# A change to a kernel

A Trainium2 kernel in raw Bass. Each change is traced through the code before it is run; then its result is given, and at the end why.

## The inputs

From the reference program:

~~~python
D_MODEL = 1024
BATCH = 1
SEQ = 512
DEPTH = 1
GRID_W = 64
CTX_LEN = 256
EPS = 1e-6
NA_HEADS = 8
HEAD_DIM = 64
NA_WIDTH = NA_HEADS * HEAD_DIM
NA_ROWS = 8
NA_COLS = 16
ROPE_THETA = 10000.0
SSD_HEADS = 8
SSD_HEAD_DIM = 64
SSD_WIDTH = SSD_HEADS * SSD_HEAD_DIM
SSD_GROUPS = 2
SSD_STATE = 128
SSD_CONV = 3
SSD_CHUNK = 128
GN = SSD_GROUPS * SSD_STATE
XBC_WIDTH = SSD_WIDTH + 2 * GN
MIX_WIDTH = NA_WIDTH + SSD_WIDTH
IN_WIDTH = 3 * NA_WIDTH + SSD_WIDTH + XBC_WIDTH + 2 * SSD_HEADS
D_FF = 2816
FFN_CONV = 3
DEPTH_2 = 2
N_META = 16
ATT_BLOCK = 128
ATT_HEADS = 16
ATT_HEAD_DIM = 64
DN_HEADS = 8
DN_HEAD_DIM = 128
DN_CONV = 4
DN_CHUNK = 64
FFN_DIM = 2816
N_ATTN_LAYERS = (DEPTH_2 + 1) // 2
N_DN_LAYERS = DEPTH_2 // 2
ATT_HD = ATT_HEADS * ATT_HEAD_DIM
DN_HD = DN_HEADS * DN_HEAD_DIM
ATT_IN = 4 * ATT_HD + ATT_HEADS
DN_IN = 4 * DN_HD + 2 * DN_HEADS
NEG = -1e30
_drawn_inputs = setup_inputs
def setup_inputs(seed=0):
    out = dict(first_inputs(seed))
    for name, value in second_inputs(seed + 1).items():
        if name != "x":
            out[name + "_2"] = value
    return out
def setup_inputs(seed=0):
    import zlib
    import numpy as np
    out = dict(_drawn_inputs(seed))
    spreads = {}
    factors = {'rpb': 3.511, 'ssd_conv_b': 7.49, 'ssd_d': 4.266, 'ffn_conv_b': 8.0}
    for name, (base, spread) in spreads.items():
        noise = np.random.default_rng([zlib.crc32(name.encode()), seed]).standard_normal(out[name].shape)
        drawn = base * np.exp(spread * noise) if base else spread * noise
        out[name] = __import__('jax').numpy.asarray(drawn.astype(out[name].dtype))
    for name, factor in factors.items():
        out[name] = (out[name] * factor).astype(out[name].dtype)
    return out
~~~

## The kernel

This version passes the check below. Parts that the changes do not touch are left out, as marked.

~~~python
from collections import deque, namedtuple
from contextlib import ExitStack
import numpy as np
import concourse.bass as bass
from concourse import mybir
F = mybir.dt.float32
R = mybir.dt.float32r
ALU = mybir.AluOpType
ACT = mybir.ActivationFunctionType
AX = mybir.AxisListType
D = 1024
KD = D // 128
S = 512
# ... lines 14 to 18 left out
NF = FF // 128
# ... lines 20 to 52 left out
class Signals:
# ... lines 54 to 58 left out
    def mark(self, sem, *event):
        self.count[sem] += 1
        self.value[(sem, *event)] = self.count[sem]
    def at(self, sem, *event):
        return self.value[(sem, *event)]
    def up(self, sem, *event):
        self.sent[sem] += 1
        assert self.value[(sem, *event)] >= self.sent[sem], (sem, event)
        return self.handles[sem]
# ... lines 68 to 70 left out
    def up(self):
        self.n += 1
        return self.sem
# ... lines 74 to 76 left out
    def wait_ge(self, sem, value):
        if self.met.get(sem.name, 0) < value:
            self.eng.wait_ge(sem, value)
            self.met[sem.name] = value
# ... lines 81 to 89 left out
def program(nc, io):
    ctx = ExitStack()
    with ctx:
        handles = {n: ctx.enter_context(nc.semaphore(n)) for n in SEMS}
        sig = Signals(handles)
        at, up = sig.at, sig.up
# ... lines 96 to 101 left out
        MUL, ADD, SUB = ALU.mult, ALU.add, ALU.subtract
# ... lines 103 to 110 left out
        def put(kind, *ix, banks=0, of=4, use=None):
            plan.append((kind, *ix))
            if use:
                banks_at[(kind, *ix)] = use
            elif banks:
                banks_at[(kind, *ix)] = [next_bank(rings[of]) for _ in range(banks)]
            for name in SIGNALS.get(kind, "").split():
                sem, _, tag = name.partition("/")
                sig.mark(sem, kind, *ix, *([tag] if tag else []))
# ... lines 120 to 200 left out
        ENDS = {1: ("ao", 0, 4), 2: ("down2", 2, 4), 3: ("do", 1, 4), 4: ("down3", 2, 3)}
# ... lines 202 to 265 left out
        state = {"load": 0, "raw": 0, "cut": 0}
# ... lines 267 to 289 left out
        def flush(before=1 << 30, now=1 << 30, spare=0):
# ... lines 291 to 324 left out
        def taken(j, then, ended=False, keep=1):
# ... lines 326 to 331 left out
            for sem in read_by(j):
                sig.mark(sem, "take", j)
# ... lines 334 to 438 left out
        def root_of(n, src, ready, scale, dst, hold=(), sums=True):
# ... lines 440 to 450 left out
        def put_spread(u, use=None):
# ... lines 452 to 455 left out
            if n > 512:
                sig.mark("rstd_d", "spread", u)
# ... lines 458 to 462 left out
        def norm_tensor(pe, w, held, free):
            def sums_(u):
                n, src, ready, _, _, _, _ = norms[u]
# ... lines 466 to 485 left out
            def busy(q, part, n):
                b, = bank("busy", q, part, n)
                held(b)
                for _ in range(n):
# ... lines 490 to 492 left out
        def norm_scalar(ac, w):
            def square(q, c):
                n, acc, src, ready, _, hold = squares[q]
# ... lines 496 to 506 left out
            def roots_(u):
                n, src, ready, scale, _, _, sums = norms[u]
# ... lines 509 to 517 left out
                ac.activation(x[0:tn, 0:cols], src[0:tn, 0:cols], ACT.Sqrt, scale=scale,
                              bias=eps[0:tn, 0:1]).then_inc(up("rooted", "roots", u), 1)
            def spread(u):
                n, _, _, _, dst, hold, _ = norms[u]
# ... lines 522 to 528 left out
        def adding(eng, w, name):
            def square(q, c):
                n, acc, _, _, adders, _ = squares[q]
# ... lines 532 to 536 left out
                i, _ = sqb_at["square", q, c]
                eng.tensor_tensor(acc, acc, sqb[i][:, 0:n], ADD).then_inc(up(name, "square", q, c), 1)
            return square
        def norm_vector(dv, w):
# ... lines 541 to 545 left out
            def spread(u):
                n, _, _, _, dst, hold, _ = norms[u]
# ... lines 548 to 644 left out
        dts = sbt(s1, "dts", [128, 6, 16])
# ... lines 646 to 683 left out
        for i in range(7):
            put("turn_x", i, banks=2, of=8)
            if i < 6:
                sig.mark("squared", "turn_x", i)
# ... lines 688 to 731 left out
        def front_sync(sp, w):
            def begin():
                sp.dma_start(cst[:, :], io["cst"]).then_inc(s.cst_in, 16)
                sp.dma_start(vec[:, :], io["vec"]).then_inc(s.vec_in, 16)
                for i, (src, n, _, _) in enumerate(comes):
# ... lines 737 to 792 left out
        def front_scalar(ac, w):
            def turn_x(i):
                _, n, dst, t0 = comes[i]
# ... lines 796 to 818 left out
            def norm1(c, x):
                a, n, g = (0, S, 0) if x == "x" else (S, CT, 1)
                i, _ = sqb_at["norm1", c, x]
                w.wait_ge(s.normed, at("normed", "norm1", c, x))
                ac.activation(hh[:, c, a:a + n], sqb[i][:, 0:n], ACT.Identity, bias=mod[:, c, g:g + 1],
                              scale=1.0).then_inc(up("hi_set", "norm1", c, x), 1)
            return {"turn_x": turn_x, "silu_c": silu_c, "ada_mm": ada_mm, "norm1": norm1}
        def front_vector(dv, w, st):
# ... lines 827 to 852 left out
            def low1(c, x):
                a, n, g = (0, S, 0) if x == "x" else (S, CT, 1)
                i, _ = sqb_at["norm1", c, x]
# ... lines 856 to 877 left out
        def front_gpsimd(po, w, st):
            def mod_(n):
# ... lines 880 to 884 left out
                po.tensor_tensor(x[:, :, :], x[:, :, :], cs[:, :, 0].unsqueeze(2).broadcast_to([128, KD, 128]),
                                 MUL).then_inc(st.up(), 1)
                w.wait_ge(st.sem, st.n)
                po.tensor_tensor(x[:, 0:4, :], x[:, 0:4, :], x[:, 4:8, :], ADD).then_inc(st.up(), 1)
                w.wait_ge(st.sem, st.n)
                po.tensor_tensor(x[:, 0:2, :], x[:, 0:2, :], x[:, 2:4, :], ADD).then_inc(st.up(), 1)
# ... lines 891 to 893 left out
                po.tensor_tensor(part[n % 3][:, :], x[:, 0, :], x[:, 1, :],
# ... lines 895 to 924 left out
        SIGNALS.update({
# ... lines 926 to 929 left out
            "steps1": "act_fn scaled",
            "rates1": "multiplied/cum scaled/neg scaled/pos multiplied/tot scaled/raw exped/cd exped/we scaled/we",
            "zero_pads": "scaled", "conv": "conved", "silu_x": "act_fn", "silu_z": "act_fn",
# ... lines 933 to 941 left out
        def na_order():
# ... lines 943 to 954 left out
            put("rates1", banks=2)
# ... lines 956 to 968 left out
        put("steps1")
# ... lines 970 to 997 left out
        def first_tensor(pe, w, held, free):
# ... lines 999 to 1022 left out
            def na_scores(u):
                m, j = divmod(u, 4)
# ... lines 1025 to 1045 left out
            def na_values(u):
                m, j = divmod(u, 4)
# ... lines 1048 to 1093 left out
        def first_scalar(ac, w):
# ... lines 1095 to 1127 left out
            def silu_x(g):
                y = xbc[:, 4 * g:4 * g + 4, :]
                w.wait_ge(s.conved, at("conved", "conv", 4 * g + 3))
                ac.activation(y, y, ACT.Silu).then_inc(up("act_fn", "silu_x", g), 1)
            def silu_z():
                w.wait_ge(s.took_a, at("took_a", "take", end_of("z") - 1))
                ac.activation(zs[:, 0, :], zs[:, 0, :], ACT.Silu).then_inc(up("act_fn", "silu_z"), 1)
# ... lines 1135 to 1157 left out
            def na_values(u):
                m, j = divmod(u, 4)
# ... lines 1160 to 1167 left out
        def first_vector(dv, w, st):
# ... lines 1169 to 1189 left out
            def softplus_(i):
                if i == 0:
# ... lines 1192 to 1195 left out
                    softplus_end(dv, w, st, dts[:, :, :].rearrange("p c h -> p (c h)"), x, a, b, c, ("softplus", 0),
# ... lines 1197 to 1228 left out
            def na_values(u):
                m, j = divmod(u, 4)
# ... lines 1231 to 1233 left out
                dv.tensor_tensor(o, o, ps[b][:, 0:128], MUL).then_inc(up("scaled", "na_values", u), 1)
            return {"rope": rope, "dt_turn": dt_turn, "softplus": softplus_, "zero_pads": zero_pads, "conv": conv,
                    "na_scores": na_scores, "na_turn": na_turn, "na_values": na_values}
        def first_gpsimd(po, w, st):
            def na_scores(u):
                m, j = divmod(u, 4)
# ... lines 1240 to 1242 left out
                for e in range(2):
                    if u >= 2:
                        w.wait_ge(s.maxed, at("maxed", "na_scores", u - 2, str(e)))
                    ins = po.tensor_tensor(bias[:, 2 * (u % 2) + e, :], rel[:, e, x0:x0 + 256], mask[:, j, :], ADD)
# ... lines 1247 to 1254 left out
        xtm = rows_of(kT).rearrange("p (c n) -> p c n", n=512)
# ... lines 1256 to 1258 left out
        x1 = [qT[:, 2 * i:2 * i + 2, :] for i in range(2)]
        cumc = sbt(sb_, "cumc", [128, 6, 16])
        ncum = sbt(sb_, "ncum", [128, 6, 16])
        wend = sbt(sb_, "wend", [128, 6, 16])
# ... lines 1263 to 1271 left out
        xw = Ms
        TOK = [128 * i for i in range(4)] + [S + 1, S + 129]
        ORDERS = [[4, 5, 0, 1, 2, 3], [5, 4, 3, 2, 1, 0]]
        TRI = ["upper", "lower"]
        STATES = [(d, ORDERS[d][n], n == 0) for n in range(5) for d in range(2)]
        sa = ExitStack()
        fhh = sbt(sa, "fhh", [128, KD, S], R)
        fhl = sbt(sa, "fhl", [128, KD, S], R)
        fh = sbt(sa, "fh", [128, 8, S], R)
        fl = sbt(sa, "fl", [128, 8, S], R)
        gp = [sbt(sa, f"gp{i}", [128, S + 2]) for i in range(2)]
        gy = [sbt(sa, f"gy{i}", [128, S]) for i in range(2)]
        sa.close()
        operand["wo"], operand["up1"], operand["down1"] = (mh, ml), (fhh, fhl), (fh, fl)
        SIGNALS.update({
            "mix": "hi_set lo_pool",
# ... lines 1288 to 1300 stand in the diff
                put(kind, u)
        for turned, ks in (((4, 5), (0, 1)), ((0,), (2, 3)), ((3,), (4, 5)), ((1, 2), (6, 7, 8, 9))):
# ... lines 1303 to 1311 stand in the diff
        for u in range(8):
            if u < 6:
                put_prep(u + 2)
            put("yout", u, banks=1, of=8)
            if u < 6:
                put("masked", u + 2)
            if u % 2 == 0:
                put("mix", u // 2)
        SQ_SSD = square_sum(S, rstd[:, 0:S], lambda m: zs[:, m, :],
                            lambda m: [("scaled", "yout", 7, "b")], lambda m: "sq_dve",
# ... lines 1322 to 1334 left out
        def put_mixs_low(m):
            put("mixs_low", m)
            sig.mark("lo_pool" if m % 2 else "lo_dve", "mixs_low", m)
# ... lines 1338 to 1342 left out
        def mixs_low(m):
            return ("lo_pool" if m % 2 else "lo_dve", "mixs_low", m)
        ready_at["wo"] = lambda p, k: [("hi_set", "mix", 3), ("lo_pool", "mix", 3)] if k < 4 else [mixs_low(k - 4)]
# ... lines 1346 to 1367 left out
        put("gp_zero")
# ... lines 1369 to 1389 left out
        def heads(x):
            return x.rearrange("p (h d) -> p h d", d=64)
        def over(x, n):
            return x.unsqueeze(2).broadcast_to([128, x.shape[1], n])
        def four(a):
            return a.rearrange("p (e n) -> p e n", e=4)
        def scan_tensor(pe, w, held, free):
            def rates1():
                b, b2 = bank("rates1")
# ... lines 1399 to 1401 left out
                w.wait_ge(s.scaled, at("scaled", "steps1"))
                pe.matmul(v[:, :, 0:8], C("upper"), dA[:, :, 0:8], start=True, stop=True)
                pe.matmul(v[:, :, 8:16], C("lower"), dA[:, :, 8:16], start=True,
                          stop=True).then_inc(up("multiplied", "rates1", "cum"), 1)
                pe.matmul(ps[b2][:, 0:96].rearrange("p (c h) -> p c h", h=16), C("ones"), dA[:, :, :], start=True,
                          stop=True).then_inc(up("multiplied", "rates1", "tot"), 1)
                free[b] = [(s.scaled, at("scaled", "rates1", "pos"))]
                free[b2] = [(s.exped, at("exped", "rates1", "cd"))]
            def turn_s(c):
                b, b2 = bank("turn_s", c)
                held(b)
                w.wait_ge(s.act_fn, at("act_fn", "silu_x", 1))
                for m in range(4):
                    ins = pe.transpose(ps[b][:, 128 * m:128 * m + 128], xbc[:, m, TOK[c]:TOK[c] + 128], C("ident"))
                ins.then_inc(up("turned", "turn_s", c, "0"), 1)
                held(b2)
                for m in range(2):
                    ins = pe.transpose(ps[b2][:, 128 * m:128 * m + 128], xbc[:, 4 + m, TOK[c]:TOK[c] + 128],
                                       C("ident"))
                ins.then_inc(up("turned", "turn_s", c, "1"), 1)
                free[b] = [(s.copied, at("copied", "turn_s", c, "0"))]
                free[b2] = [(s.copied, at("copied", "turn_s", c, "1"))]
            def state_(k):
# ... lines 1425 to 1431 stand in the diff
                    ins = pe.matmul(ps[b][:, 256 * g:256 * g + 256], Btm[:, c, 128 * g:128 * g + 128],
                                    xw[k % 4][:, 256 * g:256 * g + 256], start=True, stop=True)
                ins.then_inc(up("multiplied", "state", k), 1)
                free[b] = [(s.h_run, at("h_run", "run", k))]
            def prep(u):
                c, g = divmod(u, 2)
                b, *bs = bank("prep", u)
                held(b)
                w.wait_ge(s.act_fn, at("act_fn", "silu_x", 1))
# ... lines 1441 to 1443 left out
                for d, b in enumerate(bs):
                    held(b)
                    for e in range(4):
                        hd = 8 * d + 4 * g + e
                        ins = pe.matmul(ps[b][:, 128 * e:128 * e + 128], dA[:, c, hd:hd + 1].to_broadcast([128, 128]),
                                        C(TRI[d]), start=True, stop=True)
                    ins.then_inc(up("multiplied", "prep", u, str(d)), 1)
                    free[b] = [(s.exped, at("exped", "decay_c", u, str(d)))]
            def yout(u):
                c, g = divmod(u, 2)
# ... lines 1454 to 1459 stand in the diff
                for e in range(4):
                    o = ps[b][64 * (e % 2):64 * (e % 2) + 64, 128 * (e // 2):128 * (e // 2) + 128]
                    hd = 4 * g + e
                    for d in range(2):
                        x = 2 * (u % 2) + d
                        pe.matmul(o, x1[c % 2][:, d, 64 * hd:64 * hd + 64], Ms[x][:, 128 * e:128 * e + 128],
                                  start=d == 0, stop=False)
                        ins = pe.matmul(o, Hst[:, d, c, 64 * hd:64 * hd + 64], Cs[x][:, 128 * e:128 * e + 128],
                                        start=False, stop=d == 1)
                ins.then_inc(up("weighed", "yout", u), 1)
                free[b] = [(s.scaled, at("scaled", "yout", u, "a1"))]
            return {"rates1": rates1, "turn_s": turn_s, "state": state_, "prep": prep, "yout": yout}
        def scan_scalar(ac, w):
            def mix(m):
                w.wait_ge(s.scaled, at("scaled", "na_values", 4 * m + 3))
                w.wait_ge(s.mm_done, at("mm_done", end_of("z") - 1))
                ac.activation(by_rows(mh[:, m, 0:S]), by_columns(otm[:, m, :]),
                              ACT.Copy).then_inc(up("hi_set", "mix", m), 1)
            def steps1():
                w.wait_ge(s.vec_in, 16)
                ac.activation(small[:, 16:32], col("a_log", 0, 16), ACT.Exp).then_inc(up("act_fn", "steps1"), 1)
            def rates1():
                v = ps[bank("rates1")[1]][:, 0:96].rearrange("p (c h) -> p c h", h=16)
                w.wait_ge(s.scaled, at("scaled", "rates1", "raw"))
                ac.activation(cdec[:, :, :], v, ACT.Exp).then_inc(up("exped", "rates1", "cd"), 1)
                ac.activation(wend[:, :, :], wend[:, :, :], ACT.Exp).then_inc(up("exped", "rates1", "we"), 1)
            def turn_s(c):
                b, b2 = bank("turn_s", c)
                w.wait_ge(s.turned, at("turned", "turn_s", c, "0"))
# ... lines 1489 to 1494 stand in the diff
                    w.wait_ge(s.scaled, at("scaled", "prep", u, str(d)))
                    for e in range(4):
                        hd = 8 * d + 4 * g + e
                        ins = ac.activation(seg[d][:, 128 * e:128 * e + 128], seg[d][:, 128 * e:128 * e + 128], ACT.Exp,
                                            bias=ncum[:, c, hd:hd + 1])
                    ins.then_inc(up("exped", "decay_s", u, str(d)), 1)
            def decay_c(u):
                for d, b in enumerate(bank("prep", u)[1:]):
                    x = 2 * (u % 2) + d
# ... lines 1504 to 1506 left out
                    ac.activation(Cs[x][:, :], ps[b][:, :], ACT.Exp).then_inc(up("exped", "decay_c", u, str(d)), 1)
# ... lines 1508 to 1510 left out
            def norm2(c):
                i, _ = sqb_at["norm2", c]
                w.wait_ge(s.normed, at("normed", "norm2", c))
                ac.activation(fhh[:, c, :], sqb[i][:, 0:S], ACT.Identity, bias=mod[:, SH2 + c, 0:1],
                              scale=1.0).then_inc(up("hi_set", "norm2", c), 1)
            def take_up1(j):
# ... lines 1517 to 1521 left out
                w.wait_ge(s.pool_x, at("pool_x", "gp_zero"))
                if f >= 2:
                    w.wait_ge(s.conved, at("conved", "fconv", f - 2))
                ac.activation(gp[f % 2][:, 1:1 + S], evac(j)[0][0], ACT.Copy).then_inc(up("took_a", "take", j), 1)
            def fconv(f):
                w.wait_ge(s.conved, at("conved", "fconv", f))
                ac.activation(gy[f % 2][:, :], gy[f % 2][:, :], ACT.Silu).then_inc(up("act_fn", "fconv", f), 1)
            def glu(f):
                g = next(i for i, (g0, gn) in enumerate(GROUPS) if f < g0 + gn)
                j = first_of("up1", g) + 2 * (f - GROUPS[g][0]) + 1
                w.wait_ge(s.took_d, at("took_d", "take", j))
# ... lines 1533 to 1539 stand in the diff
            def steps1():
                w.wait_ge(s.act_fn, at("act_fn", "steps1"))
                w.wait_ge(s.sp_done, at("sp_done", "softplus", 0))
                dv.scalar_tensor_tensor(out=dA[:, :, :], in0=dts[:, :, :], scalar=-1.0,
                                        in1=small[:, 16:32].unsqueeze(1).broadcast_to([128, 6, 16]), op0=MUL,
                                        op1=MUL).then_inc(up("scaled", "steps1"), 1)
            def rates1():
                v = [ps[b][:, 0:96].rearrange("p (c h) -> p c h", h=16) for b in bank("rates1")]
                w.wait_ge(s.multiplied, at("multiplied", "rates1", "cum"))
                dv.tensor_scalar(ncum[:, :, :], v[0], -1.0, None, MUL).then_inc(up("scaled", "rates1", "neg"), 1)
                dv.tensor_copy(cumc[:, :, :], v[0]).then_inc(up("scaled", "rates1", "pos"), 1)
                w.wait_ge(s.multiplied, at("multiplied", "rates1", "tot"))
                w.wait_ge(s.scaled, at("scaled", "rates1", "neg"))
                dv.tensor_tensor(wend[:, :, :], v[1], ncum[:, :, :], ADD).then_inc(up("scaled", "rates1", "raw"), 1)
                w.wait_ge(s.exped, at("exped", "rates1", "we"))
                dv.tensor_tensor(wend[:, :, :], wend[:, :, :], dts[:, :, :],
                                 MUL).then_inc(up("scaled", "rates1", "we"), 1)
            def state_(k):
                d, c, _ = STATES[k]
                if d:
                    return
                w.wait_ge(s.copied, at("copied", "turn_s", c, "0"))
                w.wait_ge(s.scaled, at("scaled", "rates1", "we"))
                if k >= 4:
                    w.wait_ge(s.multiplied, at("multiplied", "state", k - 4))
                dv.tensor_tensor(heads(xw[k % 4][:, :]), heads(xtm[:, c, :]), over(wend[:, c, 0:8], 64),
                                 MUL).then_inc(up("scaled", "state", k), 1)
            def run(k):
                d, c, first = STATES[k]
                b, = bank("state", k)
                if first:
                    w.wait_ge(s.multiplied, at("multiplied", "state", k))
                    dv.tensor_copy(Hrun[:, d, :], ps[b][:, :]).then_inc(up("h_run", "run", k), 1)
# ... lines 1573 to 1576 left out
                w.wait_ge(s.h_run, at("h_run", "run", k - 2))
                w.wait_ge(s.exped, at("exped", "rates1", "cd"))
                dv.tensor_tensor(heads(now), heads(was), over(cdec[:, c, 8 * d:8 * d + 8], 64), MUL).then_inc(st.up(), 1)
                w.wait_ge(st.sem, st.n)
                w.wait_ge(s.multiplied, at("multiplied", "state", k))
                dv.tensor_tensor(now, now, ps[b][:, :], ADD).then_inc(up("h_run", "run", k), 1)
            def prep(u):
                c, g = divmod(u, 2)
# ... lines 1585 to 1591 left out
                for d, b in enumerate(bs):
                    w.wait_ge(s.multiplied, at("multiplied", "prep", u, str(d)))
                    w.wait_ge(s.scaled, at("scaled", "rates1", "pos"))
# ... lines 1595 to 1600 left out
            def masked(u):
                w.wait_ge(s.scaled, at("scaled", "prep", u, "cb"))
                for d in range(2):
                    x = 2 * (u % 2) + d
                    w.wait_ge(s.exped, at("exped", "decay_s", u, str(d)))
                    if u >= 2:
                        w.wait_ge(s.weighed, at("weighed", "yout", u - 2))
                    if u < 2:
                        w.wait_ge(s.multiplied, at("multiplied", "state", 9))
# ... lines 1610 to 1612 left out
            def yout(u):
                c, g = divmod(u, 2)
                b, = bank("yout", u)
                w.wait_ge(s.weighed, at("weighed", "yout", u))
                w.wait_ge(s.act_fn, at("act_fn", "silu_z"))
# ... lines 1618 to 1626 left out
                dv.tensor_tensor(dst, dst, yt[:, :, :], MUL).then_inc(up("scaled", "yout", u, "b"), 1)
# ... lines 1628 to 1633 left out
            def mixs_low(m):
                if m % 2 == 0:
                    w.wait_ge(s.hi_set, at("hi_set", "mixs", m))
                    w.wait_ge(s.normed, at("normed", "mixs", m))
                    dv.tensor_tensor(ml[:, 4 + m, :], zs[:, m, :], mh[:, 4 + m, :].bitcast(F),
                                     SUB).then_inc(up("lo_dve", "mixs_low", m), 1)
# ... lines 1640 to 1662 left out
            def low2(c):
                i, _ = sqb_at["norm2", c]
# ... lines 1665 to 1684 left out
            def take_up1(j):
# ... lines 1686 to 1690 left out
                w.wait_ge(s.act_fn, at("act_fn", "fconv", f))
# ... lines 1692 to 1700 left out
            return {"steps1": steps1, "rates1": rates1, "state": state_, "run": run, "prep": prep, "masked": masked, "yout": yout,
                    "mixs": mixs, "mixs_low": mixs_low, "gain2": gain2, "norm2": norm2, "low2": low2, "fconv": fconv, "glu": glu}, {
                "wo": take_gated, "down1": take_gated, "up1": take_up1}
        def scan_gpsimd(po, w, st):
            def x1_(c):
                i = c % 2
                w.wait_ge(s.copied, at("copied", "turn_s", c, "0"))
                if c >= 2:
                    w.wait_ge(s.weighed, at("weighed", "yout", 2 * (c - 2) + 1))
                for d in range(2):
# ... lines 1711 to 1726 stand in the diff
                                 SUB).then_inc(up("lo_pool", "mix", m), 1)
            def decay_c(u):
                c, g = divmod(u, 2)
                for d in range(2):
                    x = 2 * (u % 2) + d
                    w.wait_ge(s.exped, at("exped", "decay_c", u, str(d)))
                    po.tensor_tensor(four(Cs[x][:, :]), four(Cs[x][:, :]),
                                     xbc[:, 6 + g, TOK[c]:TOK[c] + 128].unsqueeze(1).broadcast_to([128, 4, 128]),
                                     MUL).then_inc(up("pool_x", "decay_c", u, str(d)), 1)
            def mixs_low(m):
                if m % 2:
                    w.wait_ge(s.hi_set, at("hi_set", "mixs", m))
                    po.tensor_tensor(ml[:, 4 + m, :], zs[:, m, :], mh[:, 4 + m, :].bitcast(F),
                                     SUB).then_inc(up("lo_pool", "mixs_low", m), 1)
            def gp_zero():
# ... lines 1742 to 1748 stand in the diff
        s1 = ExitStack()
        acc0 = sbt(s1, "acc0", [128, KD, L])
        hh0 = sbt(s1, "hh0", [128, KD, L], R)
        hl0 = sbt(s1, "hl0", [128, KD, L], R)
        sa = ExitStack()
        oh0 = sbt(sa, "oh0", [128, KD, L], R)
        ol0 = sbt(sa, "ol0", [128, KD, L], R)
        sb_ = ExitStack()
        cT = sbt(sb_, "cT", [16, L])
# ... lines 1758 to 1869 left out
        AHEAD = [("mix_pre0", hh0, hl0), ("ffn_pre0", hh0, hl0), ("mix_pre1", hh1, hl1), ("ffn_pre1", fhh1, fhl1)]
# ... lines 1871 to 1876 left out
        def put_x(q, c, *i):
            put("x", q, c, *i)
            if q:
                sig.mark("step_x", "x", q, c, *i, "a")
            e = x_done(q, c, *i)
            sig.mark(*e)
        def side(a, *i):
            return SIDES[a][i[0]] if i else (0, L)
        def feed_first2(what, c):
# ... lines 1886 to 1895 left out
            elif c == 2:
                put("rows", 0, 1)
                banks_at["rows", 0, 1] = bank("rows", 0, 0)
                sig.mark("copied", "rows", 0)
# ... lines 1900 to 1906 left out
        def put_rows(a, h, i):
            put("rows", a, h, i, use=[side_banks[a][1 - i]])
            if h:
                sig.mark("copied", "rows", a, i)
# ... lines 1911 to 1914 left out
        def fed_by_sides(js, a):
# ... lines 1916 to 1943 left out
            for c in range(KD):
                for j in js[:3]:
                    put("mm", j, c, 1)
                    if c == KD - 1:
                        sig.mark("mm_done", j)
# ... lines 1949 to 1959 left out
        def post_sums(q):
            stage, group, _ = ENDS[q]
# ... lines 1962 to 1973 left out
        def half_panel(q, j, i, at_mid=None):
# ... lines 1975 to 1979 left out
            sig.mark(*(("mm_done", j, 0) if i == 0 else ("mm_done", j)))
            put_take_h(j, i)
            put_square_h(q, panels[j].m, i)
        def put_take_h(j, i):
            put("take_h", j, i)
            sig.mark(half_by(j, i), "take", j, i)
# ... lines 1986 to 1988 left out
        def end_by_sides(q):
# ... lines 1990 to 2004 left out
            def products(n):
                while second and total - len(second) < n:
                    j, k, m = second.popleft()
                    put("mm", j, k, m, 1)
                    if k == kc - 1 and m == 2:
                        sig.mark("mm_done", j)
# ... lines 2011 to 2108 left out
        SIGNALS.update({
            "xturn": "turned copied", "rturn": "turned", "final": "scaled", "diag": "copied", "high": "hi_set", "square_h": "squared sq_dve", "low": "lo_dve", "rowsq": "squared", "rows": "summed", "ffn_zero": "pool_x",
            "uconv0": "copied conved act_fn", "uconv1": "copied conved normed hi_set lo_pool",
# ... lines 2112 to 2136 left out
        ASPLIT = [(0, 0, 16), (1, 0, 144), (2, 0, 272), (3, 0, 400), (4, 0, 400), (4, 400, 128)]
        BSPLIT = [(0, 0, 264), (0, 264, 264), (1, 128, 400), (2, 256, 272), (3, 384, 144), (4, 512, 16)]
        SIGNALS.update({
            "log_gates": "turned scaled sp_in/0 sp_out/0", "gates_log": "sp_in/1 sp_out/1", "gates_end": "sp_done",
            "cumulated": "turned copied/0 copied/1 scaled", "split_c": "turned hi_set copied lo_dve",
            "att_consts": "hi_set lo_dve", "pair_sq": "squared", "sig_act": "act_fn",
# ... lines 2143 to 2227 left out
        SIGNALS.update({
            "pads": "pool_x", "rates": "turned act_fn/b scaled sp_in/0 sp_out/0 act_fn/a",
            "rates_log": "sp_in/1 sp_out/1", "rates_end": "sp_done normed",
            "decays": "multiplied scaled/c scaled/e exped/d exped/e exped/g",
            "dconv": "copied", "dsilu": "act_fn", "share_set": "hi_set",
            "l2_rows": "summed/q summed/k normed copied", "l2_turn": "turned normed",
            "knorm": "rooted scaled/b", "dog": "act_fn",
            "ua": "multiplied scaled exped/y exped/x", "ub": "multiplied scaled pool_x",
            "uc": "turned scaled/k scaled/r", "uf": "multiplied scaled", "ug": "multiplied scaled/t scaled/tt",
            "uy": "multiplied copied", "uz": "multiplied copied",
            "uh": "multiplied scaled/y scaled", "ui": "multiplied scaled", "uj": "multiplied h_run copied",
            "fsq": "squared", "fsum": "summed scaled", "froot": "rooted inverted hi_set lo_dve", "fmul": "spread normed",
        })
        def tap(h, x, i):
            put("dtap", h, x, i)
            if i == 3:
                sig.mark("conved", "dtap", h, x)
        def silu_of(h, x):
            put("dsilu", h, x)
            if x < 2:
                sig.mark("squared", "dsilu", h, x)
            if x == 1 and h % 4 == 3:
                SQUARED.add(h // 4)
        def then_qkv(j, m):
            while beside:
                beside.popleft()()
            e, x = divmod(m, 3)
# ... lines 2255 to 2323 left out
        def finish(G):
# ... lines 2325 to 2332 left out
            for _ in range(14 if G else 5):
# ... lines 2334 to 2336 left out
            for e in range(4):
                put("fmul", G, e, banks=2)
                sig.mark("pool_x" if e % 2 else "scaled", "fmul", G, e)
                sig.mark("hi_set", "fmul", G, e)
                sig.mark("lo_pool" if e % 2 else "lo_dve", "fmul", G, e)
# ... lines 2342 to 2376 left out
        def last16_tensor(pe, w, held, free, kind, x, j, event):
# ... lines 2378 to 2381 left out
            for i, (t0, _) in enumerate(TILES):
# ... lines 2383 to 2388 left out
        def forget_tensor(pe, w, held, free):
# ... lines 2390 to 2481 left out
            def mixing(p, half):
# ... lines 2483 to 2488 left out
                ks = [k for k, (t0, _) in enumerate(KEYS) if t0 < q0 + wide]
# ... lines 2490 to 2504 left out
        def roots_scalar(ac, w, u, src, w_, scale):
            x, full, rest = roots[u % 4], w_ * (L // 128), L % 128
            w.wait_ge(s.spread, at("spread", "spread", u - 4))
            ac.activation(x[:, 0:full], src[:, 0:full], ACT.Sqrt, scale=scale, bias=eps[:, 0:1])
            return ac.activation(x[0:rest, full:full + w_], src[0:rest, full:full + w_], ACT.Sqrt, scale=scale,
                                 bias=eps[0:rest, 0:1])
        def forget_scalar(ac, w):
# ... lines 2512 to 2520 left out
            def att_consts():
# ... lines 2522 to 2527 left out
                ins = ac.activation(c2[:, :], cst[:, 0:L], ACT.Copy, scale=0.0)
# ... lines 2529 to 2544 left out
            def pair_norm(p, m):
                w.wait_ge(s.multiplied, at("multiplied", "pair_norm", p, m))
                for b, (t0, tn) in zip(bank("pair_norm", p, m), HALF):
                    ins = ac.activation(tq[m][:, t0:t0 + tn], ps[b][:, 0:tn], ACT.Sqrt, scale=1.0 / 64, bias=eps[:, 0:1])
                ins.then_inc(up("rooted", "pair_norm", p, m), 1)
            def sig_act(p):
                d = aog[p % 2][:, :]
                w.wait_ge(s.took_d, at("took_d", "take", first_of("sig", p)))
                ac.activation(d, d, ACT.Sigmoid).then_inc(up("act_fn", "sig_act", p), 1)
# ... lines 2554 to 2623 left out
        def forget_vector(dv, w, st):
# ... lines 2625 to 2646 left out
                dv.tensor_tensor_scan(cT[:, :], one, cT[:, :], 0.0, MUL, ADD).then_inc(up("scaled", "cumulated"), 1)
# ... lines 2648 to 2682 left out
            def row_max(p, i):
                n, _, wide = ASPLIT[i]
# ... lines 2685 to 2707 left out
            def gated(p):
                g = aog[p % 2][:, :]
                w.wait_ge(s.act_fn, at("act_fn", "sig_act", p))
# ... lines 2711 to 2742 left out
            def square_h(q, c, i):
# ... lines 2744 to 2750 left out
                k, _ = sqb_at["square_h", q, c, i]
# ... lines 2752 to 2764 left out
        def stream_scalar(ac, w):
# ... lines 2766 to 2783 left out
            def high_(a, c, *i):
                t0, tn = side(a, *i)
                name, high, _ = AHEAD[a]
                e = x_done(a, c, *i)
                w.wait_ge(handles[e[0]], at(*e))
                ac.activation(high[:, c, t0:t0 + tn], xa[c][:, t0:t0 + tn], ACT.Copy,
                              scale=col(name, c)).then_inc(up("hi_set", "high", a, c, *i), 1)
            def uconv(n, f, par):
                kind = f"uconv{par}"
                _, fp, fy = ffn[n]
# ... lines 2794 to 2802 left out
                ac.activation(y[:, t], fp[par][:, t], ACT.Copy,
                              scale=col(f"f{n}c0", f + NF * par)).then_inc(up("copied", kind, n, f), 1)
                if par == 0:
                    w.wait_ge(s.conved, at("conved", kind, n, f))
                    ac.activation(y[:, t], y[:, t], ACT.Gelu_apprx_tanh).then_inc(up("act_fn", kind, n, f), 1)
# ... lines 2808 to 2860 left out
        def stream_vector(dv, w, st):
# ... lines 2862 to 2883 left out
            def take_up(j):
# ... lines 2885 to 2887 left out
                if n == 0:
                    w.wait_ge(s.pool_x, at("pool_x", "ffn_zero", n))
# ... lines 2890 to 2894 left out
            def uconv(n, f, par):
                kind = f"uconv{par}"
                _, fp, fy = ffn[n]
# ... lines 2898 to 2904 left out
                if par:
                    g = fy[2 * (f % 2)][:, SEEN[n]]
                    w.wait_ge(s.conved, at("conved", kind, n, f))
                    w.wait_ge(s.act_fn, at("act_fn", "uconv0", n, f))
# ... lines 2909 to 2923 left out
        def stream_gpsimd(po, w, st):
            def ffn_zero(n):
# ... lines 2926 to 2928 left out
                ins.then_inc(up("pool_x", "ffn_zero", n), 1)
# ... lines 2930 to 2988 left out
        def delta_tensor(pe, w, held, free):
# ... lines 2990 to 3054 left out
            def ub(G, n):
                u = unit_at(G, n)
                b, b2 = bank("ub", G, n)
                for h in u.hs:
                    w.wait_ge(s.act_fn, at("act_fn", "dsilu", h, 1))
# ... lines 3060 to 3067 left out
            def uc(G, n):
# ... lines 3069 to 3072 left out
                for h in u.hs:
                    w.wait_ge(s.act_fn, at("act_fn", "dsilu", h, 2))
# ... lines 3075 to 3139 left out
            def uh(G, n):
# ... lines 3141 to 3143 left out
                w.wait_ge(s.h_run, at("h_run", "uj", G, n - 1))
# ... lines 3145 to 3164 left out
            def uj(G, n):
# ... lines 3166 to 3170 left out
                w.wait_ge(s.pool_x, at("pool_x", "ub", G, n))
# ... lines 3172 to 3184 left out
        def delta_scalar(ac, w):
            def rates():
                b, = bank("rates")
                w.wait_ge(s.turned, at("turned", "rates"))
                ac.activation(beta[:, :, :], last16_of("rates")[:, :, 0:8],
                              ACT.Sigmoid).then_inc(up("act_fn", "rates", "b"), 1)
                softplus_exp(ac, w, *(x[:, :] for x in dst_[:2]), "rates")
                ac.activation(small[:, 32:40], col("dn_a_log", 0, 8), ACT.Exp).then_inc(up("act_fn", "rates", "a"), 1)
# ... lines 3193 to 3200 left out
            def dconv(h, x):
# ... lines 3202 to 3204 left out
                ac.activation((dq, dk, dv_)[x][:, h, :], pad2[m % 2][:, 0:L], ACT.Copy,
                              scale=col("dnc0", 8 * x + h)).then_inc(up("copied", "dconv", h, x), 1)
            def dsilu(h, x):
                y = (dq, dk, dv_)[x][:, h, :]
                w.wait_ge(s.conved, at("conved", "dtap", h, x))
                ac.activation(y, y, ACT.Silu).then_inc(up("act_fn", "dsilu", h, x), 1)
                if x == 2:
                    return
                w.wait_ge(s.act_fn, at("act_fn", "dsilu", h, x))
# ... lines 3214 to 3216 left out
            def share_set():
                w.wait_ge(s.cst_in, 16)
                ac.activation(share[:, :], C("ones", 128, 1), ACT.Copy,
                              scale=1.0 / 32).then_inc(up("hi_set", "share_set"), 1)
# ... lines 3221 to 3229 left out
            def dog(g):
                y = ogT[:, 4 * g:4 * g + 4, :]
                w.wait_ge(s.took_d, at("took_d", "take", first_of("og") + 4 * g + 3))
                ac.activation(y, y, ACT.Silu).then_inc(up("act_fn", "dog", g), 1)
# ... lines 3234 to 3248 left out
            def uz(G, n):
                u = unit_at(G, n)
                w.wait_ge(s.multiplied, at("multiplied", "uz", G, n))
                ac.activation(u.B("TF")[0:64, :, 64:128], u.S4(bank("uz", G, n)[0])[0:64], ACT.Copy,
                              scale=-1.0).then_inc(up("copied", "uz", G, n), 1)
# ... lines 3254 to 3256 left out
            def froot(G):
                r, high, _ = froots[G]
# ... lines 3259 to 3275 left out
        def delta_vector(dv, w, st):
# ... lines 3277 to 3286 left out
            def rates():
                w.wait_ge(s.act_fn, at("act_fn", "rates", "b"))
# ... lines 3289 to 3295 left out
            def rates_end():
# ... lines 3297 to 3299 left out
                w.wait_ge(s.act_fn, at("act_fn", "rates", "a"))
# ... lines 3301 to 3313 left out
            def take_qkv(j):
                p = panels[j]
                u = pad2[p.m % 2]
                if p.group == 0 and p.m < 2:
                    w.wait_ge(s.pool_x, at("pool_x", "pads"))
# ... lines 3319 to 3350 left out
            def knorm(G):
# ... lines 3352 to 3357 left out
                w.wait_ge(s.act_fn, at("act_fn", "rates", "b"))
# ... lines 3359 to 3401 left out
            def uc(G, n):
# ... lines 3403 to 3409 left out
                w.wait_ge(s.pool_x, at("pool_x", "ub", G, n))
# ... lines 3411 to 3445 left out
            def uj(G, n):
# ... lines 3447 to 3449 left out
                if n == 0:
                    dv.tensor_copy(Sd[G][:, :], ps[b2][:, :]).then_inc(up("h_run", "uj", G, n), 1)
                    return
                s4 = Sd[G][:, :].rearrange("p (e d) -> p e d", e=4)
                w.wait_ge(s.h_run, at("h_run", "uj", G, n - 1))
# ... lines 3455 to 3458 left out
                dv.tensor_tensor(Sd[G][:, :], Sd[G][:, :], ps[b2][:, :], ADD).then_inc(up("h_run", "uj", G, n), 1)
            def fmul(G, e):
# ... lines 3461 to 3470 left out
                w.wait_ge(s.act_fn, at("act_fn", "dog", G))
                dv.tensor_tensor(y, y, ogT[:, m, :], MUL).then_inc(up("scaled", "fmul", G, e), 1)
# ... lines 3473 to 3479 left out
        def delta_gpsimd(po, w, st):
            def pads():
# ... lines 3482 to 3484 left out
                po.memset(pad2[1][:, 0:3], 0.0).then_inc(up("pool_x", "pads"), 1)
            def ub(G, n):
# ... lines 3487 to 3489 left out
                po.tensor_tensor(u.qv, u.qv, u.ex(), MUL).then_inc(up("pool_x", "ub", G, n), 1)
            def fmul(G, e):
# ... lines 3492 to 3496 left out
                w.wait_ge(s.act_fn, at("act_fn", "dog", G))
                po.tensor_tensor(y, y, ogT[:, m, :], MUL).then_inc(up("pool_x", "fmul", G, e), 1)
# ... lines 3499 to 3521 left out
        def _(sp):
# ... lines 3523 to 3526 left out
        def _(pe):
# ... lines 3528 to 3536 left out
        def _(ac):
# ... lines 3538 to 3546 left out
        def _(dv):
# ... lines 3548 to 3552 left out
        def _(po):
# ... lines 3554 to 3651 left out
~~~

## The check

Each version is built for the chip and then run in the instruction-level simulator with its race detector on. The run must end, and the outputs must be finite and agree with the reference within bounds. A version can fail by a data race, a semaphore race, a deadlock, NaN or inf, wrong values, a read of memory that it has not written, or a refusal by the build. The simulator fills memory that was never written with NaN and refuses most reads of bytes that still belong to an earlier tile.

## Change 1, to the kernel above

~~~diff
--- before.py
+++ after.py
@@ -1288,13 +1288,13 @@
             "turn_s": "turned/0 turned/1 copied/0 copied/1",
             "prep": "multiplied/cb multiplied/0 multiplied/1 scaled/cb scaled/0 scaled/1",
             "decay_s": "exped/0 exped/1", "decay_c": "exped/0 exped/1 pool_x/0 pool_x/1", "masked": "scaled/0 scaled/1",
-            "x1": "pool_x", "state": "multiplied", "run": "h_run",
+            "x1": "pool_x", "x1a": "act_fn", "state": "multiplied", "run": "h_run",
             "yout": "weighed scaled/a0 scaled/a1 scaled/b",
             "mixs": "normed hi_set", "gain2": "scaled", "norm2": "normed hi_set", "low2": "lo_dve",
             "gp_zero": "pool_x", "fconv": "conved act_fn", "glu": "hi_set lo_dve",
         })
         def put_prep(u):
-            if u % 2 == 0:
+            if u % 2 == 0 and u >= 4:
                 put("x1", u // 2)
             put("prep", u, banks=3, of=8)
             for kind in ("decay_s", "decay_c") if u < 6 else ("decay_c", "decay_s"):
@@ -1303,9 +1303,11 @@
             for c in turned:
                 put("turn_s", c, banks=2, of=8)
             for k in ks:
-                sig.mark("pool_x" if k % 2 else "scaled", "state", k)
+                sig.mark("act_fn" if k % 2 else "scaled", "state", k)
                 put("state", k, banks=1, of=8)
                 put("run", k)
+        put("x1a", 0)
+        put("x1a", 1)
         for u in range(2):
             put_prep(u)
             put("masked", u)
@@ -1425,7 +1427,7 @@
                 d, c, _ = STATES[k]
                 b, = bank("state", k)
                 held(b)
-                name = "pool_x" if d else "scaled"
+                name = "act_fn" if d else "scaled"
                 w.wait_ge(handles[name], at(name, "state", k))
                 w.wait_ge(s.copied, at("copied", "turn_s", c, "1"))
                 for g in range(2):
@@ -1454,6 +1456,8 @@
                 b, = bank("yout", u)
                 held(b)
                 w.wait_ge(s.pool_x, at("pool_x", "decay_c", u, "1"))
+                if c < 2:
+                    w.wait_ge(s.act_fn, at("act_fn", "x1a", c))
                 w.wait_ge(s.scaled, at("scaled", "masked", u, "1"))
                 for d in range(2):
                     w.wait_ge(s.h_run, at("h_run", "run", 2 * ORDERS[d].index(c) - 2 + d))
@@ -1489,6 +1493,25 @@
                 ac.activation(xtm[:, c, :], ps[b][:, :], ACT.Copy).then_inc(up("copied", "turn_s", c, "0"), 1)
                 w.wait_ge(s.turned, at("turned", "turn_s", c, "1"))
                 ac.activation(Btm[:, c, :], ps[b2][:, 0:256], ACT.Copy).then_inc(up("copied", "turn_s", c, "1"), 1)
+            def state_(k):
+                d, c, _ = STATES[k]
+                if not d:
+                    return
+                w.wait_ge(s.scaled, at("scaled", "rates1", "we"))
+                if k >= 4:
+                    w.wait_ge(s.multiplied, at("multiplied", "state", k - 4))
+                w.wait_ge(s.copied, at("copied", "turn_s", c, "0"))
+                for h in range(8):
+                    ins = ac.activation(xw[k % 4][:, 64 * h:64 * h + 64], xtm[:, c, 64 * h:64 * h + 64], ACT.Copy,
+                                        scale=wend[:, c, 8 + h:9 + h])
+                ins.then_inc(up("act_fn", "state", k), 1)
+            def x1a(c):
+                w.wait_ge(s.copied, at("copied", "turn_s", c, "0"))
+                for hd in range(16):
+                    d, h = divmod(hd, 8)
+                    ins = ac.activation(x1[c][:, d, 64 * h:64 * h + 64], xtm[:, c, 64 * h:64 * h + 64], ACT.Copy,
+                                        scale=dts[:, c, hd:hd + 1])
+                ins.then_inc(up("act_fn", "x1a", c), 1)
             def decay_s(u):
                 c, g = divmod(u, 2)
                 for d in range(2):
@@ -1533,7 +1556,7 @@
                 if g:
                     w.wait_ge(s.mm_done, at("mm_done", end_of("down1", g - 1) - 1))
                 ac.activation(fh[:, f - GROUPS[g][0], :], gy[f % 2][:, :], ACT.Copy).then_inc(up("hi_set", "glu", f), 1)
-            return {"mix": mix, "steps1": steps1, "rates1": rates1, "turn_s": turn_s, "decay_s": decay_s,
+            return {"mix": mix, "steps1": steps1, "rates1": rates1, "turn_s": turn_s, "state": state_, "x1a": x1a, "decay_s": decay_s,
                     "decay_c": decay_c, "mixs": mixs,
                     "norm2": norm2, "fconv": fconv, "glu": glu}, {"up1": take_up1}
         def scan_vector(dv, w, st):
@@ -1711,16 +1734,6 @@
                     ins = po.tensor_tensor(heads(x1[i][:, d, :]), heads(xtm[:, c, :]),
                                            over(dts[:, c, 8 * d:8 * d + 8], 64), MUL)
                 ins.then_inc(up("pool_x", "x1", c), 1)
-            def state_(k):
-                d, c, _ = STATES[k]
-                if not d:
-                    return
-                w.wait_ge(s.copied, at("copied", "turn_s", c, "0"))
-                w.wait_ge(s.scaled, at("scaled", "rates1", "we"))
-                if k >= 4:
-                    w.wait_ge(s.multiplied, at("multiplied", "state", k - 4))
-                po.tensor_tensor(heads(xw[k % 4][:, :]), heads(xtm[:, c, :]), over(wend[:, c, 8:16], 64),
-                                 MUL).then_inc(up("pool_x", "state", k), 1)
             def mix(m):
                 w.wait_ge(s.hi_set, at("hi_set", "mix", m))
                 po.tensor_tensor(by_rows(ml[:, m, 0:S]), by_columns(otm[:, m, :]), by_rows(mh[:, m, 0:S]).bitcast(F),
@@ -1742,7 +1755,7 @@
                 w.wait_ge(s.scaled, at("scaled", "gain2"))
                 po.memset(gp[0][:, :], 0.0)
                 po.memset(gp[1][:, :], 0.0).then_inc(up("pool_x", "gp_zero"), 1)
-            return {"mix": mix, "x1": x1_, "state": state_, "decay_c": decay_c, "mixs_low": mixs_low, "gp_zero": gp_zero}
+            return {"mix": mix, "x1": x1_, "decay_c": decay_c, "mixs_low": mixs_low, "gp_zero": gp_zero}
         xa = [xT[:, c, :] for c in range(KD)]
         s2 = ExitStack()
         ssum = sbt(s2, "ssum", [128, L])
~~~

### Trace

**Step 1. The diff in order.**
- SIGNALS: adds `"x1a": "act_fn"`.
- `put_prep`: `x1` is put only for u >= 4, so Pool keeps c = 2..; c = 0 and 1 lose their `pool_x` mark.
- State loop: the mark for odd k moves from `pool_x` to `act_fn`. `put("x1a", 0)` and `put("x1a", 1)` follow the loop.
- PE `state_`: d = 1 waits on `act_fn`.
- PE `yout`: a new `act_fn` wait for c < 2.
- ACT: new `state_` (writes `xw[k % 4]`, reads `xtm`, `wend`) and `x1a` (writes `x1[c]` in `qT`, reads `xtm`, `dts`), with both return-dict entries.
- Pool: `state_` is removed from code and dict.

**Step 2. Shapes and indices.** The old Pool state multiplied head h by `wend[:, c, 8 + h]`. The new one uses `wend[:, c, 8 + h:9 + h]` over columns 64h..64h+63, h = 0..7, ending at 512. In `x1a`, hd = 0 gives d 0, h 0; hd = 7 gives d 0, h 7; hd = 8 gives d 1, h 0; hd = 15 gives d 1, h 7, with scale `dts[:, c, hd]`. The old form took `dts[:, c, 8 * d:8 * d + 8]`, the same column. `x1[c]` for c = 0, 1 equals `x1[c % 2]`. Every element is written, and the values agree.

**Step 3. Legality.** Is a `[128, 1]` operand allowed as `scale` with `ACT.Copy`? The Trainium skill's ScalarE page describes scale as an immediate or a per-partition pointer operand. The kernel also has `ACT.Copy, scale=col("dnc0", 8 * x + h)` in `dconv`. All operands are in SBUF, and no new storage is allocated. This is legal.

**Step 4. Marks against increments.** `up` asserts `value >= sent`. For odd k the plan order is mark `act_fn`, then `put("state", k)`; ACT increments once in `state_`, and even k returns early. `put("x1a", c)` marks once and increments once. All printed `act_fn` increments are on ACT (`steps1`, `silu_x`, `silu_z`, `fconv` and others), so one queue still feeds the semaphore. Five marks move to it and two are added. Pool loses seven marks and seven increments: states 1, 3, 5, 7, 9 and x1 0, 1. The dispatch loop is left out; calls by plan kind are what the tables show. A leftover `at("pool_x", "x1", 0)` would be a missing key, but no printed line has one.

**Step 5. State trips.** STATES gives k1 = (1, 5), k3 = (1, 4), k5 = (1, 3), k7 = (1, 2), k9 = (1, 1).
- k = 1: turn_s 4 and 5 have been put. ACT waits for `rates1 we` and `copied turn_s 5 "0"`, then writes `xw[1]`.
- k = 5: `turn_s 3` is in the third batch. ACT waits for `multiplied state 1`, so PE has read `xw[1]`.
- k = 9: c = 1, turned in the last batch. ACT waits for `multiplied state 5`, slot 1 again.

Slot 3 is used by k = 3 and 7, and k = 7 waits for state 3. The three removed Pool waits all reappear on ACT.

**Step 6. First write of `xw`.** `xw = Ms`, whose placement is left out. Could it overlay something that only Pool's own order protected? ACT's write comes after `copied turn_s`, hence after PE's `turned`, which follows the attention products in the plan. Pool's visible attention output, `bias`, feeds those scores through DVE. The allocation lines cannot be settled from the print; no printed line shows a Pool-only reader remaining at that point.

**Step 7. `wend` and `dts` on ACT.** Exp of `wend` is ACT's own write; DVE then multiplies and signals `scaled rates1 we`, which `state_` waits for. `x1a` has no wait for `dts`. Is that read open? State 1 on the same queue already waited for `rates1 we`; DVE issued that after waiting on `sp_done` in `steps1`. The ACT queue is FIFO, so `x1a` starts after that wait. The suspicion ends there.

**Step 8. `x1a` writing `qT`.** The former Pool code for c < 2 waited only on `copied turn_s c "0"`, and the new code keeps that wait. It is ACT's own copy into `xtm` made visible by semaphore, and behind it stands PE's `turned`. PE matmuls complete in program order, so attention reads of `qT` placed earlier are finished.

**Step 9. Consumers.** PE `state_` takes `handles["act_fn"]` for d = 1 and keeps `scaled` for d = 0. PE `yout` for u = 0..3 formerly got x1 through Pool's later `decay_c`; it now has `w.wait_ge(s.act_fn, at("act_fn", "x1a", c))`. For u = 4, c = 2: Pool runs `x1(2)` before `decay_c(4)`, and `pool_x decay_c 4 "1"` covers it. The increments sit on the last activation of each group, sound on a strict FIFO engine.

**Step 10. Handover of slot 0.** `x1_(2)` overwrites `x1[0]`, last written by ACT. It waits for `weighed yout 1`, and PE reached that only after `act_fn x1a 0`. Both the write-after-write and the write-after-read are ordered. c = 3 and `yout 3` follow likewise for slot 1.

**Step 11. Waits Pool lost.** Pool no longer waits for `rates1 we`, early `copied turn_s` or `multiplied state`.
- `x1_(2)` reads `dts`: `weighed yout 1` carries ACT's `x1a`, which stands behind `rates1 we`.
- `decay_c(0)` reads `xbc[:, 6 + g]`: `exped decay_c` comes from ACT, which also executed `silu_x`; PE prep additionally waits for `act_fn silu_x 1`. ACT's own wait lines there are left out, but its queue order suffices.
- `mix` waits for `hi_set mix m`; ACT reaches that after `scaled na_values` and `mm_done`.

DVE `masked` writes `Ms` for u < 2 after `multiplied state 9`. PE reached that product after waiting for `act_fn state 9`, and earlier slots on the same queue.

**Step 12. Deadlock.** ACT now stands between turn_s batches waiting for states. State 1 needs `rates1 we`; DVE needs `exped we`, which ACT issued at the earlier `rates1` plan item. State 5 needs PE state 1, which needs ACT state 1, already issued. `turn_s 0` needs banks freed by earlier plan items. `x1a 0` and `x1a 1` need only past copies. Each wait points back in the plan, or from PE to ACT within one item, so no cycle forms.

**Step 13. Weighing.** No fault stands in the printed lines. The riskiest new access is ACT's write of `x1[c]` and its read by `yout`, closed by the added `act_fn x1a` wait, with the `dts` read closed by the earlier `rates1 we` wait on the same queue. What remains uncertain is the left-out placement of `Ms`. The forecast is a pass.

Verdict before the run: it passes the check (chance of passing: 87 in 100).

### Result

The version passed the check. It also gave the right result on a Trainium2 chip.

## Why change 1 passed

A near version failed with a data race:

~~~text
RaceCondition: Single-core race (core 0)
READ(t_kT) without proper synchronization with prior op WRITE(t_kT) which is Activation instruction #228, but this READ is only synchronized with Activation instructions through #224.
Prior Instruction I-19793 : ACT Activation wait:S[turned]>=75 out=[dt.float32@t_kT_set+2560:[[3072, 128], [1, 512]]] in=[dt.float32@ps0_set:[[512, 128], [1, 512]], 0, 1, 0] func=ActivationFunctionType.Copy  update:S[copied]++1
[cut]
~~~

From that version to this one:

~~~diff
--- before.py
+++ after.py
@@ -1501,4 +1501,5 @@
                 if k >= 4:
                     w.wait_ge(s.multiplied, at("multiplied", "state", k - 4))
+                w.wait_ge(s.copied, at("copied", "turn_s", c, "0"))
                 for h in range(8):
                     ins = ac.activation(xw[k % 4][:, 64 * h:64 * h + 64], xtm[:, c, 64 * h:64 * h + 64], ACT.Copy,
@@ -1506,4 +1507,5 @@
                 ins.then_inc(up("act_fn", "state", k), 1)
             def x1a(c):
+                w.wait_ge(s.copied, at("copied", "turn_s", c, "0"))
                 for hd in range(16):
                     d, h = divmod(hd, 8)
~~~

Moving the odd states and the first two x1 products from Pool to ACT turns a cross-engine read of `xtm` into a read of ACT's own recent write. `turn_s` writes `xtm[:, c, :]` with an ACT copy. `state_` and `x1a` now read it on the same queue, and the easy mistake is to let queue order stand in for the wait.

This version keeps `w.wait_ge(s.copied, at("copied", "turn_s", c, "0"))` in both functions. The near version differs only in lacking those two lines. Its message names a READ of `t_kT` against the write by Activation instruction #228 (I-19793), to which that read was not synchronized, only to instructions through #224. The write goes to offset 2560 = 5 × 512, so it is `turn_s` for c = 5. The reader is likely `state_(1)`, whose chunk is 5; the message does not print it.

The rule that issue order on one engine does not order a read after a write comes from the message together with the two-line diff, since both added lines are waits by ACT on ACT's own copies. The Trainium skill's VectorE page agrees, with a ScalarE accumulator output read stale by the next op. The other new reads, `wend` and `dts`, are DVE products behind `scaled rates1 we`. `yout` is held by its added `act_fn` wait.

The trace in hindsight. The forecast was right. Steps 5 and 8 decided it: the first lists the `copied` wait for k = 1, the second says the new code keeps it, "ACT's own copy into xtm made visible by semaphore". Step 13 nevertheless ranked the write of `x1[c]` as riskiest, not the read of `xtm`.

Step 11's "its queue order suffices" concerns another case and is not refuted. There Pool waits for `exped decay_c`, an increment of an ACT instruction later than `silu_x`, and the message itself counts Activation instructions "through #224", so a wait on a later one covers the earlier ones. The near version's read of `xtm` had no wait that reached instruction #228.

Step 6 rested on the left-out placement of `Ms` and on left-out readers; the result settles that no race was found there. It also settles the deadlock question of step 12.

To carry over. When work moves onto the engine that produced its input, check that each read of that input still stands behind a wait that covers the producer (its own increment or a later one), or an explicit drain, since issue order on ACT did not satisfy the race detector.
